# A change to a kernel

A Trainium2 kernel in raw Bass. Each change is traced through the code before it is run; then its result is given, and at the end why.

## The inputs

From the reference program:

~~~python
D_MODEL = 1024
BATCH = 1
SEQ = 1024
DEPTH = 2
DEC_BATCH = 8
DEC_SEQ = 8
PAST_LEN = 1024
PAGE_SIZE = 128
HEAD_DIM = 64
BLK = 128
DILATED = ((128, 1), (512, 4), (2048, 16))
N_DIL = len(DILATED)
H_A = D_MODEL // (2 * HEAD_DIM)
D_A = H_A * HEAD_DIM
QKV_A = N_DIL * 3 * D_A
D_B = D_MODEL // 2
GROUP_CH = 16
G_B = D_B // GROUP_CH
N_STATE = 64
H_C = D_MODEL // HEAD_DIM
KV_C = H_C // 4
WIN_C = 128
D_FF = 4 * D_MODEL
D_PLE = 256
N_AB = (DEPTH + 1) // 2
N_C = DEPTH // 2
RMS_EPS = 1e-6
NEG_INF = -1e30
kernel_name = 'hybrid_dilated_s5_sinkswa_decoder_step'
~~~

The reference program's inputs, by name, type and shape:

~~~text
x_prompt: float32 [1, 1024, 1024]
x_sample: float32 [8, 8, 1024]
cache_a1_kv: float32 [1, 8, 2, 128, 8, 64]
cache_a2_kv: float32 [1, 8, 2, 512, 8, 64]
cache_a3_kv: float32 [1, 8, 2, 1024, 8, 64]
state_b_re: float32 [1, 8, 32, 64]
state_b_im: float32 [1, 8, 32, 64]
cache_c_kv: float32 [1, 8, 2, 128, 4, 64]
p_prompt: float32 [2, 1, 1024, 256]
p_sample: float32 [2, 8, 8, 256]
w_in_ab: float32 [1, 1024, 5120]
w_out_ab: float32 [1, 1024, 1024]
ssm_a_re: float32 [1, 32, 64]
ssm_a_im: float32 [1, 32, 64]
ssm_log_dt: float32 [1, 32]
ssm_b_re: float32 [1, 32, 64, 16]
ssm_b_im: float32 [1, 32, 64, 16]
ssm_c_re: float32 [1, 32, 16, 64]
ssm_c_im: float32 [1, 32, 16, 64]
ssm_d: float32 [1, 512]
w_glu: float32 [1, 512, 512]
b_glu: float32 [1, 512]
w_in_c: float32 [1, 1024, 1536]
sinks_c: float32 [1, 16]
w_out_c: float32 [1, 1024, 1024]
g_pre_mix: float32 [2, 1024]
g_post_mix: float32 [2, 1024]
g_pre_ffn: float32 [2, 1024]
g_post_ffn: float32 [2, 1024]
g_ple: float32 [2, 1024]
w_ff1: float32 [2, 1024, 4096]
w_ff2: float32 [2, 4096, 1024]
w_ple: float32 [2, 256, 1024]
w_ple_gate: float32 [2, 1024, 1024]
~~~

## The kernel

This version passes the check below. Parts that the changes do not touch are left out, as marked.

~~~python
from contextlib import ExitStack, contextmanager
import concourse.bass as bass
from concourse import mybir
from concourse.alu_op_type import AluOpType as ALU
F32 = mybir.dt.float32
F32R = mybir.dt.float32r
ACT = mybir.ActivationFunctionType
AX = mybir.AxisListType.X
P = 128
D_MODEL = 1024
KC = D_MODEL // P
HEAD_DIM = 64
N_STATE = 64
H_A = 8
H_C = 16
NB, NS = 8, 8
SAMPLE = NB * NS
SEQ = 1024
T = SAMPLE + SEQ + 4
CH = T // 3
PADS = SAMPLE + SEQ
# ... lines 22 to 24 left out
ST = 16
SLOT = 2 * T
FF_BLOCKS = 16
EPS = 1e-6
ROW = 528
# ... lines 30 to 36 stand in the diff
C_GLU, C_D, C_SINK, C_SINKROW, C_EPS, N_PARAM = 80, 84, 88, 104, 105, 106
V_ARE, V_AIM, V_DT, V_X, V_R, V_TH, V_K, V_COS, V_SIN, V_ABR, V_ABI, V_CR, V_CI, V_T1, V_T2, V_T3 = range(16)
V_POW = 16
N_VEC = V_POW + 20
UNITS = ([2] * 2 + ([2] * 4 + [4] * 2) * 3 + [4] + [2] * 4 + [2] + [2, 8] * 15 + [8] + [0, 8] + [2] * 4
         + [2] * 5 + [4] + [2] * 4 + [2] + [2, 8] * 15 + [8] + [0, 8] + [2] * 4)
assert len(UNITS) == N_SLOTS
UNITS_AT = [sum(UNITS[:s]) for s in range(N_SLOTS + 1)]
# ... lines 45 to 47 left out
class Count:
    def __init__(self, sem):
        self.sem, self.base, self.extra = sem, 0, 0
    @property
    def at(self):
        return self.base + self.extra
    def add(self, n=1):
        self.extra += n
        return self.at
@contextmanager
def turns(eng, n, per):
    start = {c: c.at for c in per}
    with eng.Fori(0, n) as i:
        for c, k in per.items():
            c.base, c.extra = start[c] + i * k, 0
        yield i
    for c, k in per.items():
        assert c.extra == k, (c.sem, c.extra, k)
        c.base, c.extra = start[c] + n * k, 0
def build(nc, a):
# ... lines 68 to 71 left out
    with ExitStack() as ctx:
        def region(name, cols, *stages):
            made = []
            for stage in stages:
                with ExitStack() as s:
                    for n, c, dt in stage:
                        made.append(s.enter_context(nc.sbuf_tensor(n, [P, c], dt)))
                    assert sum(c for _, c, _ in stage) <= cols, (name, stage)
            whole = ctx.enter_context(nc.sbuf_tensor(name, [P, cols], F32))
            return whole, *made
        def sb(name, cols, dt=F32):
            return ctx.enter_context(nc.sbuf_tensor(name, [P, cols], dt))
        def sem(name):
            return ctx.enter_context(nc.semaphore(name))
        w_raw = sb("w_raw", SLOT)
        w_hi = [sb(f"w_hi{i}", SLOT, F32R) for i in range(2)]
        w_lo = [sb(f"w_lo{i}", SLOT, F32R) for i in range(2)]
# ... lines 89 to 103 stand in the diff
            "region_d", 9 * 512 + 4 * T,
            [("hid_hi0", 2 * T, F32R), ("hid_hi1", 2 * T, F32R), ("hid_lo0", 2 * T, F32R), ("hid_lo1", 2 * T, F32R)],
            [("xd", KC * T, F32)],
            [("v_sb", 9 * 512, F32), ("u_sb", 4 * T, F32)],
            [("zb", 4 * T, F32)],
            [("kc_sb", 2 * T, F32), ("vc_sb", 9 * 256, F32), ("qc_st", 2048, F32), ("on_c", 1024, F32)])
        hid_hi, hid_lo = (hid_hi0, hid_hi1), (hid_lo0, hid_lo1)
        (xa, z_hi, z_lo, va, sp_t, qb, qs, cs_s, cs_t, ocs, cstat) = region(
            "xa", KC * T,
# ... lines 113 to 125 stand in the diff
        const_in, const_made = sem("const_in"), sem("const_made")
        x_in, x_out, x_made = sem("x_in"), sem("x_out"), sem("x_made")
        sq_made, sq_used, sums_read, inv_made = sem("sq_made"), sem("sq_used"), sem("sums_read"), sem("inv_made")
        scaled, hi_act, lo_made = sem("scaled"), sem("hi_act"), sem("lo_made")
        dve_own, act_own = sem("dve_own"), sem("act_own")
        q_ready, s_mm, s_masked, max_made, exp_made = (sem(n) for n in ("q_ready", "s_mm", "s_masked", "max_made", "exp_made"))
        pt_mm, pt_taken, pv_mm, o_made, o_out = (sem(n) for n in ("pt_mm", "pt_taken", "pv_mm", "o_made", "o_out"))
        turned, zeroed = sem("turned"), sem("zeroed")
        ss_max, vec_arg = sem("ss_max"), sem("vec_arg")
        out_done, kept = sem("out_done"), sem("kept")
# ... lines 136 to 145 stand in the diff
            return t[:, :].rearrange("p (n c) -> p n c", n=n)
        XA, XD, TMP = tiles(xa, KC), tiles(xd, KC), tiles(tmp, 2)
        HH, HL = tiles(h_hi, KC), tiles(h_lo, KC)
        HIDH, HIDL = [tiles(t, 2) for t in hid_hi], [tiles(t, 2) for t in hid_lo]
        U, ZB, ZH, ZL = tiles(u_sb, 4), tiles(zb_, 4), tiles(z_hi, 4), tiles(z_lo, 4)
        V, VC, KCT = tiles(v_sb, 9), tiles(vc_sb, 9), tiles(kc_sb, 2)
        G = param[:, 0:80].rearrange("p (l k c) -> p l k c", l=2, k=5)
        QST, QCST = tiles(q_st, 8), tiles(qc_st, 16)
        OST = tiles(o_st, 2)
# ... lines 155 to 157 left out
        def prompt_cols(g, i):
            if g == 0:
                return lambda x: x[:, :, bass.ds(SAMPLE + i * P, P)]
# ... lines 161 to 183 left out
        class Units:
            def __init__(self):
                self.full, self.done, self.free = Count(full), Count(slot_done), (Count(free[0]), Count(free[1]))
            def wait(self, eng, last):
                c = self.done if last else self.full
                eng.wait_ge(c.sem, c.add())
# ... lines 190 to 207 left out
        def _(sp):
# ... lines 209 to 212 left out
            def feed(slot, first=False):
                if not first:
                    sp.wait_ge(split, spl.add())
                src = a["wall"][bass.ds(slot, 1), :, :].rearrange("a p n -> p (a n)")
                sp.dma_start(w_raw[:, :], src).then_inc(raw_in, 16)
# ... lines 218 to 226 left out
            def store(dst, src):
                sp.dma_start(dst, src).then_inc(out_done, 16)
# ... lines 229 to 231 left out
            sp.dma_start(ones[:, :], c[:, P:2 * P]).then_inc(const_in, 16)
# ... lines 233 to 238 left out
            for g in range(3):
# ... lines 240 to 256 left out
                def tile(i, nk, g=g):
                    sp.wait_ge(o_made, made.add())
                    row = og[g]
                    if g == 0:
                        sp.dma_start(row[bass.ds(i * P, P), :], o_st[:, 0:ROW]).then_inc(o_out, 16)
                        oout.add(16)
                    elif g == 1:
                        dst = row.rearrange("(h n r) c -> h r n c", h=2, r=4)[i[1], bass.ds(i[0], 1), :, :]
                        sp.dma_start(dst.rearrange("r n c -> (r n) c"), o_st[:, 0:ROW]).then_inc(o_out, 16)
                        oout.add(16)
                    else:
                        dst = row.rearrange("(n r) c -> r n c", r=8)[bass.ds(i, 1), :, :]
                        sp.dma_start(dst.rearrange("r n c -> (r n) c"), o_st[:, 0:ROW]).then_inc(o_out, 16)
# ... lines 270 to 276 left out
            sp.dma_start(tiles(qs, 3).rearrange("p g (j t) -> p g j t", j=4), qk_keep[:, :, 0:4, :]).then_inc(sx_in, 16)
            sp.dma_start(tiles(ks_new, 3).rearrange("p g (j t) -> p g j t", j=4),
                         qk_keep[:, :, 4:8, :]).then_inc(sx_in, 16)
            sp.dma_start(vs_new[0:SAMPLE, :], v_keep.rearrange("t g c -> t (g c)")).then_inc(sx_in, 16)
            used = Count(kv_used)
            def load_batch(n, b):
# ... lines 283 to 289 left out
                sp.dma_start(vb[:, 0:512], a["v"][0][bass.ds(n, 1), :, :].rearrange("n p c -> p (n c)")).then_inc(kv_in[b], 16)
                for c in range(4):
# ... lines 292 to 294 left out
                    src = a["v"][2][bass.ds(n, 1), 256 * c:256 * c + 256, :].rearrange("n (i s) c -> (n i) s c", s=16)
                    sp.dma_start(vb[:, 512 * (5 + c):512 * (6 + c)], src[:, 0:8, :]).then_inc(kv_in[b], 16)
            def load_mask(z):
                sp.dma_start(sm_sb[:, :], a["smask"][bass.ds(z, 1), :, :].rearrange("z p c -> p (z c)")).then_inc(mask_in, 16)
            masked = Count(ss_masked)
# ... lines 300 to 302 left out
            with turns(sp, 3, {used: 2, masked: 1}) as z:
# ... lines 304 to 307 left out
                sp.wait_ge(kv_used, used.add())
                load_batch(z * 2 + 3, 1)
            sp.wait_ge(kv_used, 8)
            sp.wait_ge(ss_norm, 4)
# ... lines 312 to 322 stand in the diff
            store(a["st_s"], h0[:, :])
            store(a["st_p"], sc[:, V_T1 * ST:(V_T2 + 1) * ST])
            sp.wait_ge(out_done, stored.at)
            sp.wait_ge(lo_made, LO_GLU)
            ogu = Count(og_used)
            for t in range(2):
                sp.dma_start(tiles(og_in, 2)[:, t, :].rearrange("p (g c) -> p g c", g=3),
                             og[:, P * t:P * t + P, :].rearrange("g p c -> p g c")).then_inc(og_loaded[t], 16)
            with turns(sp, 3, {ogu: 2}) as t:
                for b in range(2):
                    sp.wait_ge(og_used, ogu.add())
                    sp.dma_start(tiles(og_in, 2)[:, b, :].rearrange("p (g c) -> p g c", g=3),
                                 og[:, bass.ds(t * 256 + 256 + P * b, P), :].rearrange("g p c -> p g c"))\
                        .then_inc(og_loaded[b], 16)
            for layer in range(2):
# ... lines 338 to 373 left out
                if layer == 0:
# ... lines 375 to 387 left out
                    sp.dma_start(ktc_sb[:, :].rearrange("p (n c) -> p n c", n=NB), a["ktc"].rearrange("n p c -> p n c")).then_inc(sx_in, 16)
                    sp.dma_start(vc_in[:, :].rearrange("p (n c) -> p n c", n=NB), a["vc"].rearrange("n p c -> p n c")).then_inc(sx_in, 16)
# ... lines 390 to 400 left out
        def _(pool):
            raw, hi, done = Count(raw_in), Count(hi_made), Count(slot_done)
            def split_slot(b, wait_free=True):
                pool.wait_ge(raw_in, raw.add(16))
                if wait_free:
                    pool.wait_ge(slot_done, done.add())
                pool.tensor_tensor(w_hi[b][:, :], w_raw[:, :], ones[:, 0:1].broadcast_to([P, SLOT]), ALU.mult).then_inc(hi_made, 1)
                pool.wait_ge(hi_made, hi.add())
                pool.tensor_tensor(w_lo[b][:, :], w_raw[:, :], w_hi[b][:, :].bitcast(F32), ALU.subtract).then_inc(split, 1)
# ... lines 410 to 416 stand in the diff
        @block.tensor
        def _(pe):
            u, spl = Units(), Count(split)
            sqm, rms, lo = Count(sq_made), Count(sums_read), Count(lo_made)
            n_q, n_s, n_mask, n_exp, n_ptt, n_pt, n_pv, n_o = (
                Count(s) for s in (q_ready, s_mm, s_masked, exp_made, pt_taken, pt_mm, pv_mm, o_made))
            def sums():
                pe.wait_ge(free[0], u.free[0].at)
                for kc in range(KC):
                    pe.wait_ge(sq_made, sqm.add())
                    for c in range(3):
                        mm = pe.matmul(UNIT[0][:, c, :], ones[:, :], TMP[:, kc % 2, c * CH:(c + 1) * CH],
# ... lines 429 to 435 left out
            def features(slot, XH, XL, kcs=KC, n_units=2, done=1, arriving=False):
                WH, WL = halves(slot, kcs)
                for m in range(n_units):
# ... lines 439 to 443 left out
                    for kc in range(kcs):
                        if arriving and m == 0:
                            pe.wait_ge(lo_made, lo.add())
                        for w, x in ((WH, XH), (WL, XH), (WH, XL)):
                            first, last = kc == 0 and w is WH and x is XH, kc == kcs - 1 and x is XL
# ... lines 449 to 451 left out
                    if m == n_units - 1:
                        mm.then_inc(slot_done, done)
# ... lines 454 to 457 left out
            def values(slot, g):
                WH, WL = halves(slot, KC)
                for n, tt in enumerate(((0, 1, 2), (3, 4, 5), (6, 7), (8,))):
# ... lines 461 to 463 left out
                    for c, t in enumerate(tt):
                        pick = (lambda x: x[:, :, 0:P]) if t == 8 else prompt_cols(g, divmod(t, 2) if g == 1 else t)
                        XH, XL = pick(HH), pick(HL)
# ... lines 467 to 568 left out
            with turns(pe, 4, {qbm: 2, kvi[0]: 16 * 12, kvi[1]: 16 * 12, ssm_: 1, sse: 1, stt_: 1, spt_: 1}):
# ... lines 570 to 593 left out
                for n in range(9):
                    o = 0 if n == 0 else 320 + (n - 1) * P
                    out = psum[:, 4 + n // 4, (n % 4) * P:(n % 4 + 1) * P] if n < 8 else psum[:, 3, 384:512]
                    pe.transpose(out, s_sb[:, o:o + P], ident[:, :])
                for g in range(3):
                    mm = pe.transpose(psum[0:64, 3, g * P:g * P + P], s_sb[:, P + 64 * g:P + 64 * g + 64], ident[:, :])
# ... lines 600 to 602 left out
                for b in range(2):
                    vb = tiles((va, v_sb)[b], 9)
                    for j in range(4):
                        out = psum[:, 6, b * 64 + j * 16:b * 64 + j * 16 + 16]
                        cols = slice(b * 64 + j * 16, b * 64 + j * 16 + 16)
                        for g in range(3):
                            pe.matmul(out, VSN[0:64, g, j * P:(j + 1) * P], PT[0:64, g, cols], start=g == 0, stop=False)
                        for n in range(9):
# ... lines 611 to 650 stand in the diff
            lo.add(4)
            cmb = Count(comb_made)
            lo.add()
            with turns(pe, 4, {cmb: 2, lo: 2}):
# ... lines 655 to 733 left out
        def _(act):
            u, squ, lo, scl, rd = Units(), Count(sq_used), Count(lo_made), Count(scaled), Count(sums_read)
            xm, own = Count(x_made), Count(act_own)
# ... lines 737 to 741 left out
            def squares(ready):
# ... lines 743 to 747 left out
                act.activation(chunked(rs[:, :]), UNIT[0], ACT.Ln, bias=param[:, C_EPS:C_EPS + 1],
                               scale=1.0 / D_MODEL).then_inc(sums_read, 1)
                act.wait_ge(sums_read, rd.add())
                act.activation(rs[:, :], rs[:, :], ACT.Exp, scale=-0.5).then_inc(inv_made, 1)
            def high(dst, src, ready, n):
                act.wait_ge(ready, n)
                act.activation(dst, src, ACT.Copy).then_inc(hi_act, 1)
# ... lines 755 to 758 left out
            def take(dst, m, last, func=ACT.Copy, **kw):
                u.wait(act, last)
# ... lines 761 to 766 left out
            def take_values(buf, cols):
                for n, (t, k) in enumerate(((0, 3), (3, 3), (6, 2), (8, 1))):
# ... lines 769 to 771 left out
                    act.activation(buf[rows, t:t + k, cols], psum[rows, 3 * s:3 * s + k, 0:256], ACT.Copy).then_inc(free[s], 1)
                    u.free[s].add()
            def attend(g, heads):
                steps = heads // 2
                src = XA if heads == H_C else XA[:, 0:4, :]
                def tile(i, nk):
# ... lines 778 to 802 left out
                    def turned_out(k):
# ... lines 804 to 806 left out
                        act.activation(pt[:, o:o + 512].rearrange("p (h c) -> p h c", h=2)[:, :, 0:nk * P],
                                       psum[:, 2 + k % 2, :].rearrange("p (h c) -> p h c", h=2)[:, :, 0:nk * P],
                                       ACT.Copy).then_inc(pt_taken, 1)
# ... lines 810 to 814 left out
                    if heads == H_C:
                        act.wait_ge(w_dif, n_sc.add())
                        act.activation(stat[:, 48:64], stat[:, 32:48], ACT.Exp).then_inc(w_exp, 1)
# ... lines 818 to 841 left out
            with turns(act, 4, {smx: 1, stm: 1, kvu: 2}):
                act.wait_ge(ss_max, smx.add())
                act.activation(s_sb[:, :], s_sb[:, :], ACT.Exp, bias=sstat[:, 0:1], accum_out=sstat[:, 1:2]).then_inc(ss_exp, 1)
# ... lines 845 to 847 left out
                act.activation(PT[0:64, 0:3, :], psum[0:64, 3, 0:384].rearrange("p (g c) -> p g c", g=3), ACT.Copy)
                act.activation(PT[:, 3:11, :], psum[:, 4:6, :].rearrange("p b (n c) -> p (b n) c", c=P), ACT.Copy)
                act.activation(PT[:, 11, :], psum[:, 3, 384:512], ACT.Copy).then_inc(st_taken, 1)
            def vec(v):
                return sc[:, v * ST:(v + 1) * ST]
            act.wait_ge(ssm_in, 32)
            act.activation(vec(V_DT), vec(V_DT), ACT.Exp).then_inc(vec_act, 1)
            act.wait_ge(vec_arg, 1)
# ... lines 856 to 861 stand in the diff
                act.activation(ZB[:, m, :], ZB[:, m, :], ACT.Gelu_apprx_tanh).then_inc(act_own, 1)
                high(ZH[:, m, :], ZB[:, m, :], act_own, own.add())
            lo.add(4)
            act.wait_ge(out_done, OUT_S5)
# ... lines 866 to 874 left out
            high(HH[:, 0:4, 0:SAMPLE], tiles(oas, 4), spv_taken, 4)
# ... lines 876 to 883 left out
            for layer in range(2):
                if layer == 1:
# ... lines 886 to 903 left out
                    act.activation(PTC[0:64, 8:16, :], psum[0:64, 6:8, :].rearrange("p b (n c) -> p (b n) c", c=P),
                                   ACT.Copy).then_inc(st_taken, 1)
# ... lines 906 to 952 left out
        def _(dve):
            u, lo, hi, inv_, own = Units(), Count(lo_made), Count(hi_act), Count(inv_made), Count(dve_own)
# ... lines 955 to 957 left out
            def step(ins):
                ins.then_inc(dve_own, 1)
                dve.wait_ge(dve_own, own.add())
# ... lines 961 to 963 left out
            def copy(dst, src):
                return dve.tensor_scalar(dst, src, 1.0, None, ALU.mult)
            def low(dst, src, high_):
                dve.wait_ge(hi_act, hi.add())
                dve.tensor_tensor(dst, src, high_.bitcast(F32), ALU.subtract).then_inc(lo_made, 1)
# ... lines 969 to 982 left out
            def residual(layer, kind):
                inverse()
                dve.wait_ge(x_in, xin.add(16))
                for kc in range(KC + 1):
# ... lines 987 to 990 left out
                    if kc:
                        dve.wait_ge(dve_own, own.at - (1 if kc < KC else 0))
                        dve.tensor_tensor(XA[:, kc - 1, :], XA[:, kc - 1, :], XD[:, kc - 1, :], ALU.add).then_inc(x_made, 1)
            def attend(g, heads):
                steps = heads // 2
                def tile(i, nk):
                    for k in range(steps):
# ... lines 998 to 1003 left out
                        dve.tensor_tensor(out, psum[:, k % 2, :].rearrange("p (h c) -> p h c", h=2)[:, :, 0:nk * P],
                                          m.unsqueeze(1).broadcast_to([P, 2, nk * P]), ALU.add).then_inc(s_masked, 1)
# ... lines 1006 to 1014 left out
                    if heads == H_C:
                        dve.wait_ge(max_made, n_s.at - 0 * steps)
                        dve.tensor_tensor(stat[:, 32:48], param[:, C_SINK:C_SINK + 16], stat[:, 0:16], ALU.add).then_inc(w_dif, 1)
# ... lines 1018 to 1062 left out
            with turns(dve, 4, {ssm_: 2, mi: 16, own: 3, sse: 1, spv: 2, stt_: 1}) as z:
# ... lines 1064 to 1078 left out
                dve.tensor_tensor(s_sb[:, 320:SK].rearrange("p (b c) -> p b c", b=2), psum[:, 1:3, :],
                                  sm_sb[:, 320:SK].rearrange("p (b c) -> p b c", b=2), ALU.add).then_inc(ss_masked, 1)
                step(dve.tensor_copy(sstat[:, 4:5], nsink[:, 0:1]))
                dve.tensor_reduce(sstat[:, 0:1], s_sb[:, :], AX, ALU.max, negate=True).then_inc(ss_max, 1)
                dve.wait_ge(ss_exp, sse.add())
                step(dve.reciprocal(sstat[:, 2:3], sstat[:, 1:2]))
                dve.tensor_scalar(s_sb[:, :], s_sb[:, :], sstat[:, 2:3], None, ALU.mult).then_inc(ss_norm, 1)
                dve.wait_ge(kv_used, spv.add(2))
                for par in range(2):
                    rows = slice(64 * par, 64 * par + 64)
                    src = psum[rows, 6, 0:128].rearrange("p (b j c) -> p b j c", b=2, j=4)[:, :, :, 8 * par:8 * par + 8]
# ... lines 1090 to 1102 left out
            dve.wait_ge(ssm_in, 32)
            dve.wait_ge(vec_act, 1)
# ... lines 1105 to 1117 left out
            dve.wait_ge(vec_act, 2)
# ... lines 1119 to 1132 left out
            vv(V_CI, V_CI, V_T1, ALU.mult)
            step(dve.tensor_copy(vec(V_POW), vec(V_COS)))
            step(dve.tensor_copy(vec(V_POW + 1), vec(V_SIN)))
            for k in range(10):
                w = V_POW + 2 * k
                if k:
                    vv(V_T1, w - 2, w - 2, ALU.mult)
                    vv(V_T2, w - 1, w - 1, ALU.mult)
                    vv(w, V_T1, V_T2, ALU.subtract)
                    vv(w + 1, w - 2, w - 1, ALU.mult)
                    vs(w + 1, w + 1, 2.0, ALU.mult)
                vv(V_T1, w, w, ALU.mult)
                vv(V_T2, w + 1, w + 1, ALU.mult)
                vv(V_T1, V_T1, V_T2, ALU.add)
# ... lines 1147 to 1258 stand in the diff
            vv(V_T1, V_X, V_CR, ALU.mult)
            vv(V_T2, V_TH, V_CI, ALU.mult)
            vv(V_T1, V_T1, V_T2, ALU.subtract)
            vv(V_T2, V_X, V_CI, ALU.mult)
            vv(V_T3, V_TH, V_CR, ALU.mult)
            dve.tensor_tensor(vec(V_T2), vec(V_T2), vec(V_T3), ALU.add).then_inc(state_out, 1)
            for m in range(4):
                low(ZL[:, m, :], ZB[:, m, :], ZH[:, m, :])
            for m in range(4):
                dve.wait_ge(free[m % 2], UNITS_AT[W_GLU] // 2 + m // 2 + 1)
# ... lines 1269 to 1276 left out
            with turns(dve, 4, {ogl[0]: 16, ogl[1]: 16, own: 20, n_we: 2, hi: 2, lo: 2}) as t:
                for b in range(2):
# ... lines 1279 to 1288 left out
                    dve.tensor_tensor(D, W[:, 0:8].unsqueeze(1).broadcast_to([P, 3, 8]), nm, ALU.subtract).then_inc(w_dif, 1)
# ... lines 1290 to 1306 left out
            for layer in range(2):
                if layer == 1:
# ... lines 1309 to 1319 left out
                    for j in range(2):
                        for o in range(2):
                            for par in range(2):
                                src = XA[64 * par:64 * par + 64, 4 * j + 2 * o:4 * j + 2 * o + 2, 0:SAMPLE]
# ... lines 1324 to 1339 left out
                    dve.tensor_tensor(S8, S8, cstat[:, 24:32].unsqueeze(2).broadcast_to([P, NB, SKC]), ALU.mult).then_inc(ss_norm, 1)
                    dve.wait_ge(spv_mm, 1)
                    OC = tiles(ocs, 8)
                    O = psum[:, 0:2, :].rearrange("p b (n c) -> p (b n) c", n=4)
                    for j in range(2):
                        for o in range(2):
                            for par in range(2):
                                src = O[64 * o:64 * o + 64, :, j * 64 + o * 32 + par * 8:j * 64 + o * 32 + 32]
# ... lines 1348 to 1395 left out
def _layouts(i):
# ... lines 1397 to 1469 left out
    h0 = [states(f(k)[0].transpose(1, 2, 0)) for k in ("state_b_re", "state_b_im")]
    out["h0"] = np.stack(h0, 1).reshape(P, -1)
    bm, cm_ = np.zeros((4, P, 4, 2, P), np.float32), np.zeros((4, P, 4, 2, P), np.float32)
    for g in range(32):
        blk, gl = divmod(g, 8)
# ... lines 1475 to 1532 left out
~~~

## The check

Each version is built for the chip and then run in the instruction-level simulator with its race detector on. The run must end, and the outputs must be finite and agree with the reference within bounds. A version can fail by a data race, a semaphore race, a deadlock, NaN or inf, wrong values, a read of memory that it has not written, or a refusal by the build. The simulator fills memory that was never written with NaN and refuses most reads of bytes that still belong to an earlier tile.

## Change 1, to the kernel above

~~~diff
--- before.py
+++ after.py
@@ -30,7 +30,7 @@
 GAINS = ("pre_mix", "post_mix", "pre_ffn", "post_ffn", "ple")
 SK = 128 + 3 * SAMPLE + 512 + 512
 SKC = ROWS_C + SAMPLE
-S5_STEPS = 192
+S5_STEPS = 22
 W_U, W_QKV, W_GLU, W_OUT = 0, 2, 20, (21, 69)
 W_FF, W_PLE, W_GATE = (25, 73), (57, 105), (59, 107)
 W_QC, W_KC, W_VC, N_SLOTS = 63, 67, 68, 111
@@ -89,15 +89,15 @@
         ident, ones, mask, param = sb("ident", P), sb("ones", P), sb("mask", 3 * P), sb("param", N_PARAM)
         oas = sb("oas", 4 * SAMPLE)
         nsink = sb("nsink", 17)
-        (_, tmp, rs, q_st, sm, pr, pt, o_st, stat, vs_new, ks_new, sstat, sc, scb, hs_re, hs_im, h0, bt,
+        (_, tmp, rs, q_st, sm, pr, pt, o_st, stat, vs_new, ks_new, sstat, sc, scb, hs_re, hs_im, h0, bt, last,
          og_in, c_acc, c_w, ktc_sb, vc_in, cm_sb) = region(
             "region_e", 5680,
             [("tmp", 2 * T, F32), ("rs", T, F32)],
             [("q_st", 1024, F32), ("sm", 1024, F32), ("pr", 1024, F32), ("pt", 1024, F32),
              ("o_st", 2 * ROW, F32), ("stat", 128, F32)],
             [("vs_new", 3 * 512, F32), ("ks_new", 12 * SAMPLE, F32), ("sstat", 16, F32)],
-            [("sc", N_VEC * ST, F32), ("scb", N_VEC * 4, F32), ("hs_re", 256, F32), ("hs_im", 256, F32),
-             ("h0", 2 * ST * NB, F32), ("bt", 512, F32)],
+            [("sc", N_VEC * ST, F32), ("scb", N_VEC * 4, F32), ("hs_re", 1024, F32), ("hs_im", 1024, F32),
+             ("h0", 2 * ST * NB, F32), ("bt", 2048, F32), ("last", 8, F32)],
             [("og_in", 2 * 3 * ROW, F32), ("c_acc", 1024, F32), ("c_w", 128, F32)],
             [("ktc_sb", 2048, F32), ("vc_in", 2048, F32), ("cm_sb", NB * SKC, F32)])
         (_, hid_hi0, hid_hi1, hid_lo0, hid_lo1, xd, v_sb, u_sb, zb_, kc_sb, vc_sb, qc_st, on_c) = region(
@@ -113,13 +113,16 @@
             [("z_hi", 4 * T, F32R), ("z_lo", 4 * T, F32R)],
             [("va", 9 * 512, F32), ("sp_t", 12 * P, F32), ("qb", 960, F32), ("qs", 12 * SAMPLE, F32)],
             [("cs_s", NB * SKC, F32), ("cs_t", 2048, F32), ("ocs", 512, F32), ("cstat", 64, F32)])
-        (_, h_hi, h_lo, kt_sb0, kt_sb1, s_sb, sm_sb, b_blk, c_blk, tr, ti, gr, gi, xt1, xt2, sr, si) = region(
+        (_, h_hi, h_lo, kt_sb0, kt_sb1, s_sb, sm_sb, b_blk, c_blk, tr0, ti0, tr1, ti1, gr, gi, xt1, xt2,
+         xs1, xs2, sr, si, sj, tp) = region(
             "region_bc", 2 * KC * T,
             [("h_hi", KC * T, F32R), ("h_lo", KC * T, F32R)],
             [("kt_sb0", 4 * sum(ROWS), F32), ("kt_sb1", 4 * sum(ROWS), F32), ("s_sb", SK, F32), ("sm_sb", SK, F32)],
             [("b_blk", 1024, F32), ("c_blk", 1024, F32)]
-            + [(n, SEQ, F32) for n in ("tr", "ti", "gr", "gi", "xt1", "xt2", "sr", "si")])
+            + [(n, SEQ, F32) for n in ("tr0", "ti0", "tr1", "ti1", "gr", "gi", "xt1", "xt2", "xs1", "xs2", "sr", "si", "sj")]
+            + [("tp", 2048, F32)])
         kt_sb = (kt_sb0, kt_sb1)
+        tr, ti = (tr0, tr1), (ti0, ti1)
         psum = ctx.enter_context(nc.psum_tensor("psum", [P, 8, 512], F32))
         raw_in, hi_made, split, slot_done = sem("raw_in"), sem("hi_made"), sem("split"), sem("slot_done")
         full, free = sem("full"), (sem("free0"), sem("free1"))
@@ -136,10 +139,13 @@
         sx_in, kv_in, kv_used, mask_in = sem("sx_in"), (sem("kv_in0"), sem("kv_in1")), sem("kv_used"), sem("mask_in")
         qb_made, ss_mm, ss_masked, ss_exp, ss_norm = (sem(n) for n in ("qb_made", "ss_mm", "ss_masked", "ss_exp", "ss_norm"))
         st_mm, st_taken, spv_mm, spv_taken = (sem(n) for n in ("st_mm", "st_taken", "spv_mm", "spv_taken"))
-        ssm_in, blk_in, blk_used, vec_act, vec_dve, bu_mm, bu_used = (
-            sem(n) for n in ("ssm_in", "blk_in", "blk_used", "vec_act", "vec_dve", "bu_mm", "bu_used"))
-        hs_made, ys_mm, h_made, h_used, y_mm, y_made, z_made, state_out = (
-            sem(n) for n in ("hs_made", "ys_mm", "h_made", "h_used", "y_mm", "y_made", "z_made", "state_out"))
+        ssm_in, b_in, b_used, blk_in, vec_act, vec_dve, bu_mm, bu_used = (
+            sem(n) for n in ("ssm_in", "b_in", "b_used", "blk_in", "vec_act", "vec_dve", "bu_mm", "bu_used"))
+        turns_seeded, powers_made, level_prod, level_made, scb_made, xs_made, sr_made, si_made, last_made, pool_own = (
+            sem(n) for n in ("turns_seeded", "powers_made", "level_prod", "level_made", "scb_made", "xs_made", "sr_made",
+                             "si_made", "last_made", "pool_own"))
+        hs_made, ys_mm, h_used, y_made, state_out = (
+            sem(n) for n in ("hs_made", "ys_mm", "h_used", "y_made", "state_out"))
         w_dif, w_exp, comb_made = sem("w_dif"), sem("w_exp"), sem("comb_made")
         og_loaded, og_used = (sem("og_loaded0"), sem("og_loaded1")), sem("og_used")
         def tiles(t, n):
@@ -312,11 +318,17 @@
             sp.wait_ge(spv_taken, 4)
             sp.dma_start(sc[:, 0:3 * ST], a["ssm"]).then_inc(ssm_in, 16)
             sp.dma_start(h0[:, :], a["h0"]).then_inc(ssm_in, 16)
-            sp.dma_start(b_blk[:, :], a["bmat"][0]).then_inc(blk_in, 16)
-            sp.dma_start(c_blk[:, :], a["cmat"][0]).then_inc(blk_in, 16)
-            ymm = Count(y_mm)
-            with turns(sp, 3, {ymm: 1}) as b:
-                sp.wait_ge(y_mm, ymm.add())
+            blk = (b_blk, c_blk)
+            for b in range(4):
+                if b >= 2:
+                    sp.wait_ge(b_used, b - 1)
+                sp.dma_start(blk[b % 2][:, :], a["bmat"][b]).then_inc(b_in, 16)
+            for b in range(2):
+                sp.wait_ge(b_used, b + 3)
+                sp.dma_start(blk[b][:, :], a[("bmat", "cmat")[b]][0]).then_inc(blk_in, 16)
+            hus = Count(h_used)
+            with turns(sp, 3, {hus: 4}) as b:
+                sp.wait_ge(h_used, hus.add(4))
                 sp.dma_start(b_blk[:, :], a["bmat"][bass.ds(b + 1, 1)].rearrange("b p c -> p (b c)")).then_inc(blk_in, 16)
                 sp.dma_start(c_blk[:, :], a["cmat"][bass.ds(b + 1, 1)].rearrange("b p c -> p (b c)")).then_inc(blk_in, 16)
             sp.wait_ge(state_out, 1)
@@ -410,7 +422,37 @@
             pool.wait_ge(const_in, 64)
             split_slot(0, wait_free=False)
             split_slot(1, wait_free=False)
-            with turns(pool, (N_SLOTS - 3) // 2, {raw: 32, hi: 2, done: 2}):
+            with turns(pool, W_GLU // 2, {raw: 32, hi: 2, done: 2}):
+                split_slot(0)
+                split_slot(1)
+            prod, lev, xsm, hus, sim, pown, las = (
+                Count(s) for s in (level_prod, level_made, xs_made, h_used, si_made, pool_own, last_made))
+            def level(t, k):
+                n = 1 << k
+                pool.wait_ge(level_prod, prod.add())
+                pool.tensor_tensor(tr[t % 2][:, n:2 * n], tp[:, 0:n], tp[:, 512:512 + n], ALU.subtract)
+                pool.tensor_tensor(ti[t % 2][:, n:2 * n], tp[:, 1024:1024 + n], tp[:, 1536:1536 + n], ALU.add).then_inc(level_made, 1)
+            def forward(t):
+                pool.wait_ge(xs_made, xsm.add())
+                pool.wait_ge(h_used, hus.at)
+                hus.add()
+                pool.tensor_tensor(si[:, :], xs1[:, :], ti[t % 2][:, :], ALU.mult)
+                pool.tensor_tensor(sj[:, :], xs2[:, :], tr[t % 2][:, :], ALU.mult).then_inc(pool_own, 1)
+                pool.wait_ge(pool_own, pown.add())
+                pool.tensor_tensor(si[:, :], si[:, :], sj[:, :], ALU.add).then_inc(si_made, 1)
+                pool.wait_ge(si_made, sim.add())
+                pool.tensor_tensor(last[:, 4 + t:5 + t], si[:, SEQ - 1:SEQ], ones[:, 0:1], ALU.mult).then_inc(last_made, 1)
+                pool.wait_ge(last_made, las.add())
+            with turns(pool, 4, {prod: 16, xsm: 4, hus: 4, sim: 4, pown: 4, las: 4}):
+                for t in range(2):
+                    for k in range(6, 10):
+                        level(t, k)
+                for t in range(4):
+                    forward(t)
+                    if t < 2:
+                        for k in range(6, 10):
+                            level(t + 2, k)
+            with turns(pool, (N_SLOTS - W_GLU - 3) // 2, {raw: 32, hi: 2, done: 2}):
                 split_slot(0)
                 split_slot(1)
             split_slot(0)
@@ -611,40 +653,49 @@
                             mm = pe.matmul(out, vb[:, n, j * P:(j + 1) * P], PT[:, 3 + n, cols], start=False, stop=n == 8)
                     mm.then_inc(kv_used, 1)
             pe.wait_ge(spv_taken, 4)
-            bi, hsm, vd, ym, hm, bus = Count(blk_in), Count(hs_made), Count(vec_dve), Count(y_made), Count(h_made), Count(bu_used)
+            bi, vd, ym, srm, sim, bus, hus = (Count(s) for s in (blk_in, vec_dve, y_made, sr_made, si_made, bu_used, h_used))
             BB = b_blk[:, :].rearrange("p (t c s) -> p t c s", t=4, c=2)
             CB = c_blk[:, :].rearrange("p (t c s) -> p t c s", t=4, c=2)
-            HSR, HSI = tiles(hs_re, 4), tiles(hs_im, 4)
-            with turns(pe, 4, {bi: 32, hsm: 1, vd: 1, ym: 1, hm: 4, bus: 5}) as b:
+            for b in range(4):
+                B = (b_blk, c_blk)[b % 2][:, :].rearrange("p (t c s) -> p t c s", t=4, c=2)
+                pe.wait_ge(b_in, 16 * (b + 1))
+                for c in range(2):
+                    for t in range(4):
+                        mm = pe.matmul(psum[:, b, c * 256 + t * 64:c * 256 + t * 64 + 64], B[:, t, c, :],
+                                       U[:, b:b + 1, 0:SAMPLE], start=True, stop=True)
+                mm.then_inc(b_used, 1)
+            HSR, HSI = tiles(hs_re, 16), tiles(hs_im, 16)
+            pe.wait_ge(hs_made, 1)
+            with turns(pe, 4, {bi: 32, vd: 1, ym: 1, srm: 4, sim: 4, bus: 4}) as b:
                 ub = U[:, bass.ds(b, 1), :]
                 pe.wait_ge(blk_in, bi.add(32))
-                pe.wait_ge(bu_used, bus.add() - 1)
-                for c in range(2):
-                    for t in range(4):
-                        mm = pe.matmul(psum[:, 7, c * 256 + t * 64:c * 256 + t * 64 + 64], BB[:, t, c, :],
-                                       ub[:, :, 0:SAMPLE], start=True, stop=True)
-                mm.then_inc(bu_mm, 1)
-                pe.wait_ge(hs_made, hsm.add())
-                pe.wait_ge(y_made, ym.add() - 1)
-                for t in range(4):
-                    for c, H in ((0, HSR), (1, HSI)):
-                        mm = pe.matmul(psum[:, 6, 0:SAMPLE], CB[:, t, c, :], H[:, t, :],
-                                       start=t == 0 and c == 0, stop=t == 3 and c == 1)
-                mm.then_inc(ys_mm, 1)
-                pe.wait_ge(vec_dve, vd.add())
-                for t in range(4):
-                    pe.wait_ge(bu_used, bus.add() - 1)
+                pe.wait_ge(y_made, ym.at)
+                ym.add()
+                def inputs(t):
+                    pe.wait_ge(bu_used, bus.add())
                     for c in range(2):
                         for n in range(2):
                             mm = pe.matmul(psum[:, 2 * c + n, :], BB[:, t, c, :],
                                            ub[:, :, SAMPLE + n * 512:SAMPLE + n * 512 + 512], start=True, stop=True)
                     mm.then_inc(bu_mm, 1)
-                    pe.wait_ge(h_made, hm.add())
+                inputs(0)
+                for t in range(4):
+                    for c, H in ((0, HSR), (1, HSI)):
+                        mm = pe.matmul(psum[:, 6, 0:SAMPLE], CB[:, t, c, :], H[:, bass.ds(b * 4 + t, 1), :],
+                                       start=t == 0 and c == 0, stop=t == 3 and c == 1)
+                mm.then_inc(ys_mm, 1)
+                for t in range(4):
+                    if t < 3:
+                        inputs(t + 1)
+                    if t == 0:
+                        pe.wait_ge(vec_dve, vd.add())
+                    pe.wait_ge(sr_made, srm.add())
+                    pe.wait_ge(si_made, sim.add())
                     for n in range(2):
                         for c, H in ((0, sr), (1, si)):
                             mm = pe.matmul(psum[:, 4 + n, :], CB[:, t, c, :], H[:, n * 512:n * 512 + 512],
                                            start=t == 0 and c == 0, stop=t == 3 and c == 1, skip_group_check=True)
-                    mm.then_inc(*((y_mm, 1) if t == 3 else (h_used, 1)))
+                    mm.then_inc(h_used, 1)
             pe.wait_ge(lo_made, lo.add(4))
             slot_ready()
             features(W_GLU, ZH, ZL, kcs=4, n_units=4)
@@ -856,6 +907,34 @@
             act.activation(vec(V_R), vec(V_X), ACT.Exp)
             act.activation(vec(V_SIN), vec(V_K), ACT.Sin)
             act.activation(vec(V_COS), vec(V_COS), ACT.Sin).then_inc(vec_act, 1)
+            BT, TP = bt[:, :].rearrange("p (c t l) -> p c t l", c=2, t=ST), tiles(tp, 4)
+            SCB = tiles(scb, N_VEC)
+            scm, srm, sim, lev, aown = (Count(s) for s in (scb_made, sr_made, si_made, level_made, act_own))
+            def table(b, t):
+                R_, I_ = tr[t % 2], ti[t % 2]
+                act.activation(R_[:, 0:64], BT[:, 0, bass.ds(b * 4 + t, 1), :].rearrange("p a l -> p (a l)"), ACT.Copy)
+                act.activation(I_[:, 0:64], BT[:, 1, bass.ds(b * 4 + t, 1), :].rearrange("p a l -> p (a l)"), ACT.Copy)\
+                    .then_inc(act_own, 1)
+                act.wait_ge(act_own, own.add())
+                for k in range(6, 10):
+                    n = 1 << k
+                    act.wait_ge(level_made, lev.at)
+                    lev.add()
+                    wr, wi = SCB[:, V_POW + 2 * k, t:t + 1], SCB[:, V_POW + 2 * k + 1, t:t + 1]
+                    for q, (src, w) in enumerate(((R_, wr), (I_, wi), (I_, wr), (R_, wi))):
+                        mm = act.activation(TP[:, q, 0:n], src[:, 0:n], ACT.Copy, scale=w)
+                    mm.then_inc(level_prod, 1)
+            with turns(act, 4, {scm: 1, srm: 4, sim: 4, lev: 16, own: 4}) as b:
+                act.wait_ge(scb_made, scm.add())
+                act.wait_ge(si_made, sim.at)
+                table(b, 0)
+                table(b, 1)
+                for t in range(2, 4):
+                    act.wait_ge(sr_made, srm.add())
+                    act.wait_ge(si_made, sim.add())
+                    table(b, t)
+                srm.add(2)
+                sim.add(2)
             act.wait_ge(y_made, 4)
             act.wait_ge(zeroed, 2)
             for m in range(4):
@@ -1147,112 +1226,112 @@
                 vs(V_T1, V_T1, -0.5, ALU.mult, 1.5, ALU.add)
                 vv(w, w, V_T1, ALU.mult)
                 vv(w + 1, w + 1, V_T1, ALU.mult)
-            bum, ysm, hus, ymm = Count(bu_mm), Count(ys_mm), Count(h_used), Count(y_mm)
             SC, SCB = tiles(sc, N_VEC), tiles(scb, N_VEC)
-            HS = [t[:, :].rearrange("p (t n s) -> p t n s", t=4, n=NB) for t in (hs_re, hs_im)]
+            SC4 = SC.rearrange("p v (b t) -> p v b t", b=4)
+            HS4 = [t[:, :].rearrange("p (b t n) -> p b t n", b=4, t=4) for t in (hs_re, hs_im)]
             HF = [t[:, :].rearrange("p (tn s) -> p tn s", s=NS) for t in (hs_re, hs_im)]
-            H0 = h0[:, :].rearrange("p (c t n) -> p c t n", c=2, t=ST)
             CB = c_blk[:, :].rearrange("p (t c s) -> p t c s", t=4, c=2)
-            BT = bt[:, :].rearrange("p (c t l) -> p c t l", c=2, t=4)
-            def wide(v, n):
-                return SCB[:, v, :].unsqueeze(2).broadcast_to([P, 4, n])
-            def x4(t, n):
-                return t[:, 0:4 * n].rearrange("p (t n) -> p t n", t=4)
+            BT = bt[:, :].rearrange("p (c t l) -> p c t l", c=2, t=ST)
             def tt(out, x, y, op):
                 step(dve.tensor_tensor(out, x, y, op))
-            own_at = own.at
-            with turns(dve, 4, {own: S5_STEPS, bum: 5, ysm: 1, hus: 3, ymm: 1}) as b:
-                step(copy(SCB, SC[:, :, bass.ds(b * 4, 4)]))
-                dve.wait_ge(bu_mm, bum.add())
-                br, bi_ = (psum[:, 7, 256 * c:256 * c + 256].rearrange("p (t n) -> p t n", t=4) for c in range(2))
-                hr_, hi_ = tiles(hs_re, 4), tiles(hs_im, 4)
-                tt(x4(xt1, 64), br, wide(V_CR, 64), ALU.mult)
-                tt(x4(xt2, 64), bi_, wide(V_CI, 64), ALU.mult)
-                tt(hr_, x4(xt1, 64), x4(xt2, 64), ALU.subtract)
-                tt(x4(xt1, 64), br, wide(V_CI, 64), ALU.mult)
-                dve.tensor_tensor(x4(xt2, 64), bi_, wide(V_CR, 64), ALU.mult).then_inc(bu_used, 1)
-                dve.wait_ge(bu_used, b * 5 + 1)
-                tt(hi_, x4(xt1, 64), x4(xt2, 64), ALU.add)
-                AB = [x4(t, NB) for t in (gr, gi)]
-                tt(AB[0], wide(V_ABR, NB), wide(V_ABR, NB), ALU.max)
-                tt(AB[1], wide(V_ABI, NB), wide(V_ABI, NB), ALU.max)
-                abr, abi = gr[:, 0:32], gi[:, 0:32]
-                def advance(pr_, pi_, cr_, ci_):
-                    tt(xt1[:, 0:32], pr_, abr, ALU.mult)
-                    tt(xt1[:, 32:64], pi_, abi, ALU.mult)
-                    tt(xt1[:, 0:32], xt1[:, 0:32], xt1[:, 32:64], ALU.subtract)
-                    tt(cr_, cr_, xt1[:, 0:32], ALU.add)
-                    tt(xt1[:, 0:32], pr_, abi, ALU.mult)
-                    tt(xt1[:, 32:64], pi_, abr, ALU.mult)
-                    tt(xt1[:, 0:32], xt1[:, 0:32], xt1[:, 32:64], ALU.add)
-                    tt(ci_, ci_, xt1[:, 0:32], ALU.add)
-                for c in range(2):
-                    step(copy(x4(xt2, 8) if c == 0 else xt2[:, 32:64].rearrange("p (t n) -> p t n", t=4),
-                              H0[:, c, bass.ds(b * 4, 4), :]))
-                advance(xt2[:, 0:32], xt2[:, 32:64], HF[0][:, :, 0], HF[1][:, :, 0])
-                for s in range(1, NS):
-                    advance(HF[0][:, :, s - 1], HF[1][:, :, s - 1], HF[0][:, :, s], HF[1][:, :, s])
-                for c in range(2):
-                    step(copy(H0[:, c, bass.ds(b * 4, 4), :], HS[c][:, :, :, NS - 1]))
-                dve.tensor_scalar(hs_im[:, :], hs_im[:, :], -1.0, None, ALU.mult).then_inc(hs_made, 1)
+            def wide(v, n):
+                return SC[:, v, :].unsqueeze(2).broadcast_to([P, ST, n])
+            def wide4(v):
+                return SC4[:, v].unsqueeze(3).broadcast_to([P, 4, 4, SAMPLE])
+            def x16(t, n):
+                return t[:, 0:ST * n].rearrange("p (t n) -> p t n", t=ST)
+            dve.wait_ge(b_used, 4)
+            br, bi_ = (psum[:, 0:4, 256 * c:256 * c + 256].rearrange("p b (t n) -> p b t n", t=4) for c in range(2))
+            x1, x2 = (t[:, :].rearrange("p (b t n) -> p b t n", b=4, t=4) for t in (xt1, xt2))
+            tt(x1, br, wide4(V_CR), ALU.mult)
+            tt(x2, bi_, wide4(V_CI), ALU.mult)
+            tt(HS4[0], x1, x2, ALU.subtract)
+            tt(x1, br, wide4(V_CI), ALU.mult)
+            dve.tensor_tensor(x2, bi_, wide4(V_CR), ALU.mult).then_inc(bu_used, 1)
+            dve.wait_ge(bu_used, 1)
+            tt(HS4[1], x1, x2, ALU.add)
+            tt(x16(gr, NB), wide(V_ABR, NB), wide(V_ABR, NB), ALU.max)
+            tt(x16(gi, NB), wide(V_ABI, NB), wide(V_ABI, NB), ALU.max)
+            NH = ST * NB
+            abr, abi, t1, t2, t3, t4 = gr[:, 0:NH], gi[:, 0:NH], *(xt1[:, NH * i:NH * i + NH] for i in range(4))
+            def advance(pr_, pi_, cr_, ci_):
+                dve.tensor_tensor(t1, pr_, abr, ALU.mult)
+                dve.tensor_tensor(t2, pi_, abi, ALU.mult)
+                dve.tensor_tensor(t3, pr_, abi, ALU.mult)
+                tt(t4, pi_, abr, ALU.mult)
+                dve.tensor_tensor(t1, t1, t2, ALU.subtract)
+                tt(t3, t3, t4, ALU.add)
+                dve.tensor_tensor(cr_, cr_, t1, ALU.add)
+                tt(ci_, ci_, t3, ALU.add)
+            advance(h0[:, 0:NH], h0[:, NH:2 * NH], HF[0][:, :, 0], HF[1][:, :, 0])
+            for s in range(1, NS):
+                advance(HF[0][:, :, s - 1], HF[1][:, :, s - 1], HF[0][:, :, s], HF[1][:, :, s])
+            for c in range(2):
+                step(dve.tensor_copy(h0[:, c * NH:(c + 1) * NH], HF[c][:, :, NS - 1]))
+            dve.tensor_scalar(hs_im[:, :], hs_im[:, :], -1.0, None, ALU.mult).then_inc(hs_made, 1)
+            dve.memset(BT[:, 0, :, 0:1], 1.0)
+            step(dve.memset(BT[:, 1, :, 0:1], 0.0))
+            for k in range(6):
+                n = 1 << k
+                wr, wi = wide(V_POW + 2 * k, n), wide(V_POW + 2 * k + 1, n)
+                er, ei = BT[:, 0, :, 0:n], BT[:, 1, :, 0:n]
+                dve.tensor_tensor(x16(xt1, n), er, wr, ALU.mult)
+                dve.tensor_tensor(x16(xt2, n), ei, wi, ALU.mult)
+                dve.tensor_tensor(x16(gr, n), er, wi, ALU.mult)
+                tt(x16(gi, n), ei, wr, ALU.mult)
+                dve.tensor_tensor(BT[:, 0, :, n:2 * n], x16(xt1, n), x16(xt2, n), ALU.subtract)
+                tt(BT[:, 1, :, n:2 * n], x16(gr, n), x16(gi, n), ALU.add)
+            bi, bum, ysm, hus, lev, xsm, srm, las = (
+                Count(s) for s in (blk_in, bu_mm, ys_mm, h_used, level_made, xs_made, sr_made, last_made))
+            def wide_b(v):
+                return SCB[:, v, :].unsqueeze(2).broadcast_to([P, 4, P])
+            def x4(t):
+                return t[:, 0:4 * P].rearrange("p (t n) -> p t n", t=4)
+            with turns(dve, 4, {own: S5_STEPS, bi: 32, bum: 4, ysm: 1, hus: 4, lev: 16, xsm: 4, srm: 4, las: 4}) as b:
+                copy(SCB, SC[:, :, bass.ds(b * 4, 4)]).then_inc(scb_made, 1)
+                dve.wait_ge(scb_made, b + 1)
+                dve.wait_ge(blk_in, bi.add(32))
+                cre, cim = CB[:, :, 0, :], CB[:, :, 1, :]
+                dve.tensor_tensor(x4(gr), cre, wide_b(V_CR), ALU.mult)
+                dve.tensor_tensor(x4(gi), cim, wide_b(V_CI), ALU.mult)
+                dve.tensor_tensor(x4(xt1), cre, wide_b(V_CI), ALU.mult)
+                tt(x4(xt2), cim, wide_b(V_CR), ALU.mult)
                 dve.wait_ge(ys_mm, ysm.add())
-                cre, cim = CB[:, :, 0, :], CB[:, :, 1, :]
-                tt(x4(gr, P), cre, wide(V_CR, P), ALU.mult)
-                tt(x4(gi, P), cim, wide(V_CI, P), ALU.mult)
-                tt(x4(xt1, P), cre, wide(V_CI, P), ALU.mult)
-                tt(x4(xt2, P), cim, wide(V_CR, P), ALU.mult)
-                tt(cre, x4(gr, P), x4(gi, P), ALU.subtract)
-                step(dve.scalar_tensor_tensor(cim, x4(xt1, P), -1.0, x4(xt2, P), ALU.mult, ALU.subtract))
-                step(dve.memset(BT[:, 0, :, 0:1], 1.0))
-                step(dve.memset(BT[:, 1, :, 0:1], 0.0))
-                for k in range(6):
-                    n = 1 << k
-                    wr, wi = wide(V_POW + 2 * k, n), wide(V_POW + 2 * k + 1, n)
-                    er, ei = BT[:, 0, :, 0:n], BT[:, 1, :, 0:n]
-                    tt(x4(xt1, n), er, wr, ALU.mult)
-                    tt(x4(xt2, n), ei, wi, ALU.mult)
-                    tt(BT[:, 0, :, n:2 * n], x4(xt1, n), x4(xt2, n), ALU.subtract)
-                    tt(x4(xt1, n), er, wi, ALU.mult)
-                    tt(x4(xt2, n), ei, wr, ALU.mult)
-                    tt(BT[:, 1, :, n:2 * n], x4(xt1, n), x4(xt2, n), ALU.add)
-                dve.tensor_copy(xt1[:, 0:4], xt2[:, 0:4]).then_inc(vec_dve, 1)
-                for t in range(4):
-                    step(dve.tensor_copy(tr[:, 0:64], BT[:, 0, t, :]))
-                    step(dve.tensor_copy(ti[:, 0:64], BT[:, 1, t, :]))
-                    for k in range(6, 10):
-                        n = 1 << k
-                        wr, wi = SCB[:, V_POW + 2 * k, t:t + 1], SCB[:, V_POW + 2 * k + 1, t:t + 1]
-                        dve.tensor_scalar(xt1[:, 0:n], ti[:, 0:n], wi, None, ALU.mult)
-                        step(dve.tensor_scalar(xt2[:, 0:n], tr[:, 0:n], wi, None, ALU.mult))
-                        dve.scalar_tensor_tensor(tr[:, n:2 * n], tr[:, 0:n], wr, xt1[:, 0:n], ALU.mult, ALU.subtract)
-                        step(dve.scalar_tensor_tensor(ti[:, n:2 * n], ti[:, 0:n], wr, xt2[:, 0:n], ALU.mult, ALU.add))
-                    dve.wait_ge(bu_mm, bum.add())
-                    ur, ui = psum[:, 0:2, :].rearrange("p b c -> p (b c)"), psum[:, 2:4, :].rearrange("p b c -> p (b c)")
-                    dve.tensor_tensor(xt1[:, :], ur, tr[:, :], ALU.mult)
-                    step(dve.tensor_tensor(xt2[:, :], ui, ti[:, :], ALU.mult))
-                    tt(gr[:, :], xt1[:, :], xt2[:, :], ALU.add)
-                    dve.tensor_tensor(xt1[:, :], ui, tr[:, :], ALU.mult)
-                    dve.tensor_tensor(xt2[:, :], ur, ti[:, :], ALU.mult).then_inc(bu_used, 1)
-                    dve.wait_ge(bu_used, b * 5 + t + 2)
-                    tt(gi[:, :], xt1[:, :], xt2[:, :], ALU.subtract)
-                    if t:
-                        dve.wait_ge(h_used, hus.add())
-                    r = SCB[:, V_R, t:t + 1].broadcast_to([P, SEQ])
-                    dve.tensor_tensor_scan(xt1[:, :], r, gr[:, :], 0.0, ALU.mult, ALU.add)
-                    step(dve.tensor_tensor_scan(xt2[:, :], r, gi[:, :], 0.0, ALU.mult, ALU.add))
-                    dve.tensor_tensor(gr[:, :], xt1[:, :], tr[:, :], ALU.mult)
-                    step(dve.tensor_tensor(gi[:, :], xt2[:, :], ti[:, :], ALU.mult))
-                    tt(sr[:, :], gr[:, :], gi[:, :], ALU.subtract)
-                    dve.tensor_tensor(gr[:, :], xt1[:, :], ti[:, :], ALU.mult)
-                    step(dve.tensor_tensor(gi[:, :], xt2[:, :], tr[:, :], ALU.mult))
-                    dve.tensor_tensor(si[:, :], gr[:, :], gi[:, :], ALU.add).then_inc(h_made, 1)
-                    dve.wait_ge(h_made, b * 4 + t + 1)
-                    copy(SC[:, V_X, bass.ds(b * 4 + t, 1)], sr[:, SEQ - 1:SEQ])
-                    step(copy(SC[:, V_TH, bass.ds(b * 4 + t, 1)], si[:, SEQ - 1:SEQ]))
-                dve.wait_ge(y_mm, ymm.add())
+                dve.tensor_tensor(cre, x4(gr), x4(gi), ALU.subtract)
+                dve.scalar_tensor_tensor(cim, x4(xt1), -1.0, x4(xt2), ALU.mult, ALU.subtract).then_inc(vec_dve, 1)
+                dve.wait_ge(vec_dve, b + 1)
                 z, ub = ZB[:, bass.ds(b, 1), :], U[:, bass.ds(b, 1), :]
                 d = param[:, bass.ds(b + C_D, 1)]
                 dve.scalar_tensor_tensor(z[:, 0, 0:SAMPLE], ub[:, 0, 0:SAMPLE], d, psum[:, 6, 0:SAMPLE], ALU.mult, ALU.add)
+                for t in range(4):
+                    TR, TI = tr[t % 2], ti[t % 2]
+                    dve.wait_ge(level_made, lev.add(4))
+                    dve.wait_ge(bu_mm, bum.add())
+                    ur, ui = psum[:, 0:2, :].rearrange("p b c -> p (b c)"), psum[:, 2:4, :].rearrange("p b c -> p (b c)")
+                    dve.tensor_tensor(xt1[:, :], ur, TR[:, :], ALU.mult)
+                    step(dve.tensor_tensor(xt2[:, :], ui, TI[:, :], ALU.mult))
+                    tt(gr[:, :], xt1[:, :], xt2[:, :], ALU.add)
+                    dve.tensor_tensor(xt1[:, :], ui, TR[:, :], ALU.mult)
+                    dve.tensor_tensor(xt2[:, :], ur, TI[:, :], ALU.mult).then_inc(bu_used, 1)
+                    dve.wait_ge(bu_used, b * 4 + t + 2)
+                    tt(gi[:, :], xt1[:, :], xt2[:, :], ALU.subtract)
+                    dve.wait_ge(last_made, las.at)
+                    las.add()
+                    r = SCB[:, V_R, t:t + 1].broadcast_to([P, SEQ])
+                    dve.tensor_tensor_scan(xs1[:, :], r, gr[:, :], 0.0, ALU.mult, ALU.add)
+                    dve.tensor_tensor_scan(xs2[:, :], r, gi[:, :], 0.0, ALU.mult, ALU.add).then_inc(xs_made, 1)
+                    dve.wait_ge(xs_made, xsm.add())
+                    dve.wait_ge(h_used, hus.at)
+                    hus.add()
+                    dve.tensor_tensor(xt1[:, :], xs1[:, :], TR[:, :], ALU.mult)
+                    step(dve.tensor_tensor(xt2[:, :], xs2[:, :], TI[:, :], ALU.mult))
+                    dve.tensor_tensor(sr[:, :], xt1[:, :], xt2[:, :], ALU.subtract).then_inc(sr_made, 1)
+                    dve.wait_ge(sr_made, srm.add())
+                    step(dve.tensor_copy(last[:, t:t + 1], sr[:, SEQ - 1:SEQ]))
+                dve.wait_ge(last_made, las.at)
+                copy(SC[:, V_X, bass.ds(b * 4, 4)], last[:, 0:4])
+                step(copy(SC[:, V_TH, bass.ds(b * 4, 4)], last[:, 4:8]))
+                dve.wait_ge(h_used, hus.at)
                 dve.scalar_tensor_tensor(z[:, 0, SAMPLE:PADS], ub[:, 0, SAMPLE:PADS], d,
                                          psum[:, 4:6, :].rearrange("p b c -> p (b c)"), ALU.mult, ALU.add).then_inc(y_made, 1)
             dve.memset(ZB[:, :, PADS:T], 0.0).then_inc(zeroed, 1)
~~~

### Trace

1. Hunks in order.
 - `S5_STEPS` goes from 192 to 22.
 - Region_e: `hs_re`, `hs_im` and `bt` grow, and `last` is new.
 - Region_bc: two table pairs `tr0..ti1`, plus `xs1, xs2, sj, tp`.
 - Semaphores: `b_in, b_used, level_prod, level_made, scb_made, xs_made, sr_made, si_made, last_made, pool_own` and two unused ones are added; `h_made` and `y_mm` go.
 - SP: four `bmat` loads through `b_blk`/`c_blk` on `b_in`, then the paired loads on `blk_in`.
 - Pool: weight splitting is cut at `W_GLU`, with `level` and `forward` between.
 - PE: sample inputs for all blocks in banks 0-3, then a pipelined loop over banks 0-6.
 - ACT: builds tables into `tr/ti` and products into `tp`.
 - DVE: a sample recurrence over 16 states at once, `BT` seeded once, and a shorter loop.

2. Space. Region_e: 576 + 144 + 1024 + 1024 + 256 + 2048 + 8 = 5080 columns of 5680. Region_bc: 2048 + 13 * 1024 + 2048 = 17408 of 2 * 8 * 1092 = 17472. Both asserts hold, and the regions keep their sizes. The unpacked names match the stage order.

3. The `turns` counts.
 - DVE `own` per block: one `tt` on `x4(xt2)`, five steps in each of four `t`, and one final step: 1 + 20 + 1 = 22.
 - `lev.add(4)` four times gives 16; `las`, `hus`, `srm` and `xsm` give 4 each.
 - PE: `inputs` runs four times, so `bus` is 4.
 - Pool: 4 tables of 4 levels give `prod` 16.
 - ACT: `own` 4, `lev` 16; `srm` and `sim` are 2 + 2.

4. Does the split of the Pool loop lose slots or block? Two initial splits plus 10 * 2 cover slots 0-21; 44 * 2 more plus one reach 111. The last split before S5, slot 21, needs slot 19 done, and slot 19 precedes `W_GLU = 20`. No cycle here.

5. The new first loads on SP: `for b in range(4)`, with `if b >= 2: sp.wait_ge(b_used, b - 1)` and `sp.dma_start(blk[b % 2][:, :], a["bmat"][b]).then_inc(b_in, 16)`.
 - At b=0 the DMA into `b_blk` is issued. At b=1 the DMA into `c_blk` follows with no wait, so both are in flight on `b_in`.
 - At b=2 SP waits `b_used >= 1`; at b=3 it waits `b_used >= 2`.
 - Overwriting is guarded: `b_blk` is reloaded only after PE's first group.

6. The reader: `pe.wait_ge(b_in, 16 * (b + 1))`. At b=0 PE waits for 16 and reads `b_blk`. Which increments can meet that 16? DMA 0 and DMA 1 can each add up to 16, and up to 32 is outstanding. The Trainium skill on DMA says that up to 16 engines post their increments independently, that completion is not FIFO per issuing engine, and that with two DMAs in flight on one semaphore the lower threshold can pass early. Its remedy is one semaphore per in-flight slot. So 16 can come from DMA 1 alone, or from a mixture, with `b_blk` not fully landed.

7. Does another line close it? PE's earlier wait is `spv_taken` 4, which precedes the loads. No other semaphore reports DMA 0. At b=1 the threshold 32 is the full total of the two issued, because DMA 2 waits for `b_used` 1 and that group finishes only after its own wait. DMA 2 can, however, be issued before PE's wait for 32, so that wait is ambiguous too: DMA 2 may supply 16 while DMA 1 lags. At b=2 the threshold 48 can likewise be met with DMA 3 in flight. Only 64 is unambiguous. The suspicion stands.

8. Contrast with the other DMA counts. `blk_in` is waited at 32 per pair, and the next pair waits `h_used` at 4(b+1), so nothing beyond the threshold is in flight. `ssm_in` is waited at 32 for two loads. `og_in`'s two halves use `og_loaded[0]` and `og_loaded[1]`. `b_in` lacks that separation.

9. PSUM. Each sample group writes bank b in eight disjoint 64-column pieces, 512 fp32 in all, nothing accumulating. DVE reads after `b_used` 4, and PE's `inputs(0)` waits `bu_used` 1, attached to the last read. Later `inputs(t)` waits 4b + t + 1, the use before it. Banks 4-6 are rewritten only after `y_made` b. DVE reads bank 6 after `ys_mm` and banks 4-5 after `h_used` 4b + 4. These are ordered.

10. Tables. For t=2, ACT overwrites `tr0/ti0` after `sr_made` 4b+1 and `si_made` 4b+1, so both readers of t=0 have finished. At block start it waits `scb_made` b+1 and `si_made` 4b, which cover t=2 and t=3. `tp` is rewritten only after the previous `level_made`. DVE waits four levels per table, transitively covering ACT's first 64 columns.

11. `forward`. Pool reads `xs1, xs2` after `xs_made`; DVE rescans only after `last_made` 4b + t. `si` is rewritten after `h_used` 4b + t, and so is `sr` on DVE. Pool's dependent reads follow `pool_own` and `si_made`. Columns 0-3 and 4-7 of `last` have separate writers, and DVE reads both after `last_made` 4b + 4.

12. Deadlock. PE's `inputs(t+1)` needs DVE's `bu_used` of t, which DVE posts before waiting on `h_used`. Pool's `forward(0)` needs only tables already made. No cycle appears.

13. Sample recurrence. `abr` is 128 columns, `HF[:, :, s]` is 128 and `h0` halves are 128. Unstepped DVE producers are followed by a stepped one before being consumed, so they are ordered by completion. `br` has three free dimensions, one PSUM input only.

14. Left open: `bt` and `last` now reach columns 3024-5080 and cover part of `o_st` (from 4096), whose final store DMA is waited on in lines not printed. The Trainium skill gives ACTIVATE per-partition scale pointers, so `scale=w` is acceptable.

15. Ranking. The shared `b_in` is met first, at PE's first wait for 16, and no printed line separates DMA 0's increments from DMA 1's. On a chip it could appear as stale `b_blk`. The detector is expected to name the wait that different increments can meet; a data-race report is the second possibility, and a pass would require it to assume in-order DMA completion on one queue. The forecast is a semaphore race.

Verdict before the run: it fails with a semaphore race (chance of passing: 22 in 100).

### Result

The version failed with a semaphore race.

~~~text
SemaphoreRace: PE (I-4370) waits for semaphore $152 b_in >= 16, which can be met by SP (I-362) (incremented it to 16) and also by SP (I-363) (incremented it to 32): on hardware the wait may pass after either.
~~~

## Trying a fix

Steps 6 and 7 found this. I-362 is the load of `bmat[0]`, I-363 that of `bmat[1]`; PE's wait `b_in >= 16` means the first, but both are in flight on `$152`. Giving each buffer its own semaphore also mends the waits for 32 and 48.

~~~diff
--- before.py
+++ after.py
@@ -140,6 +140,7 @@
         qb_made, ss_mm, ss_masked, ss_exp, ss_norm = (sem(n) for n in ("qb_made", "ss_mm", "ss_masked", "ss_exp", "ss_norm"))
         st_mm, st_taken, spv_mm, spv_taken = (sem(n) for n in ("st_mm", "st_taken", "spv_mm", "spv_taken"))
-        ssm_in, b_in, b_used, blk_in, vec_act, vec_dve, bu_mm, bu_used = (
-            sem(n) for n in ("ssm_in", "b_in", "b_used", "blk_in", "vec_act", "vec_dve", "bu_mm", "bu_used"))
+        ssm_in, b_used, blk_in, vec_act, vec_dve, bu_mm, bu_used = (
+            sem(n) for n in ("ssm_in", "b_used", "blk_in", "vec_act", "vec_dve", "bu_mm", "bu_used"))
+        b_in = (sem("b_in0"), sem("b_in1"))
         turns_seeded, powers_made, level_prod, level_made, scb_made, xs_made, sr_made, si_made, last_made, pool_own = (
             sem(n) for n in ("turns_seeded", "powers_made", "level_prod", "level_made", "scb_made", "xs_made", "sr_made",
@@ -323,5 +324,5 @@
                 if b >= 2:
                     sp.wait_ge(b_used, b - 1)
-                sp.dma_start(blk[b % 2][:, :], a["bmat"][b]).then_inc(b_in, 16)
+                sp.dma_start(blk[b % 2][:, :], a["bmat"][b]).then_inc(b_in[b % 2], 16)
             for b in range(2):
                 sp.wait_ge(b_used, b + 3)
@@ -659,5 +660,5 @@
             for b in range(4):
                 B = (b_blk, c_blk)[b % 2][:, :].rearrange("p (t c s) -> p t c s", t=4, c=2)
-                pe.wait_ge(b_in, 16 * (b + 1))
+                pe.wait_ge(b_in[b % 2], 16 * (b // 2 + 1))
                 for c in range(2):
                     for t in range(4):
~~~

Each semaphore now has one load in flight. PE waits for 16, 16, 32, 32, and `b_used` holds each second load behind PE's wait for the first on the same semaphore. The patch adds one semaphore and moves no buffer or loop count. The main remaining risk is a fault hidden behind this one, such as Pool waiting for slots 20 and 21 while the left-out SP feeds come too late; nothing printed shows such a fault, so a pass is likelier. Chance of passing: 80 in 100.

The patched version passed the check.

The patch cures the fault: the run confirms that no wait of PE's on these loads can now be met by the wrong one. It was not run on a chip. Both loads still fly together, so the overlap and the rest of the change are kept. The hunks were tested only together. The forecast's worry about slots 20 and 21 guessed at left-out SP lines, and the pass shows no such block in the simulator.

## Why change 1 failed

For a wait for at least a count, an uncounted increment is safe when ordered after the wait or after the counted ones; the second load was ordered after neither. The Trainium skill on DMA asks for one semaphore per in-flight slot. Before the change, `blk_in` was waited on for both loads of a pair, and the next pair waited for `y_mm`. On a chip PE could multiply a partly loaded `b_blk`.

The trace in hindsight. The forecast was right, with 22 in 100 for a pass. Step 6 decided it, and step 5 supplied the two unguarded loads. The recounts in steps 2, 3 and 4 hold. Step 1's list of removed semaphores is incomplete: `blk_used` and `z_made` go as well.

Step 12 is false in "Pool's `forward(0)` needs only tables already made": it also waits for `xs_made` from DVE and for `h_used` 4b. Its conclusion that there is no cycle is borne out by the patched version, which keeps those lines. Step 7 says of b=1 that 32 is "the full total of the two issued" and itself corrects this, since the b=2 load may already be issued.

Step 14 left the `o_st` overlap to unprinted lines. The patched version keeps that layout and passes the simulator, which settles the check but not the chip.

To carry over. When several DMA loads increment one semaphore, check for each wait that every increment it does not count is ordered after the wait, or after the increments it counts; if one is ordered after neither, the wait does not identify which load landed.
